# A change to a kernel

A Trainium2 kernel in Tile for eight cores. Each change is traced through the code before it is run; then its result is given, and at the end why.

## The inputs

From the reference program:

~~~python
D_MODEL = 1024
BATCH = 1
SEQ = 512
DEPTH = 1
HEAD_DIM = 64
NSA_HEADS = D_MODEL // (2 * HEAD_DIM)
NSA_KV_GROUPS = max(1, NSA_HEADS // 4)
NSA_HPG = NSA_HEADS // NSA_KV_GROUPS
NSA_CMP_LEN = 32
NSA_CMP_STRIDE = 16
NSA_CMP_HID = 128
NSA_SEL_BLOCK = 64
NSA_SEL_TOP = 16
NSA_WINDOW = 512
NSA_Q_CHUNK = 64
MOBA_HEADS = D_MODEL // (2 * HEAD_DIM)
MOBA_BLOCK = 256
MOBA_TOP = 3
MOBA_Q_CHUNK = 32
N_EXPERTS = 32
TOP_K = 4
D_FF = 1024
SWIGLU_LIMIT = 7.0
SWIGLU_ALPHA = 1.702
MOE_BLOCK = 128
EPS = 1e-6
NEG = -1e30
FORCE_SCORE = 1e4
NSA_W = NSA_HEADS * HEAD_DIM
NSA_KV_W = NSA_KV_GROUPS * HEAD_DIM
MOBA_W = MOBA_HEADS * HEAD_DIM
MIX_W = NSA_W + MOBA_W
IN_WIDTHS = (NSA_W, NSA_KV_W, NSA_KV_W, NSA_KV_W, NSA_KV_W, NSA_KV_W, NSA_KV_W,
             3 * NSA_HEADS, MOBA_W, MOBA_W, MOBA_W)
IN_W = sum(IN_WIDTHS)
kernel_name = 'hybrid_nsa_moba_moe_block'
_gather_blocks = jax.vmap(jax.vmap(lambda blocks, idx: blocks[idx]))
_drawn_inputs = setup_float32
def setup_float32(seed: int = 0) -> dict:
    key = jax.random.key(0)
    ks = jax.random.split(key, 21)
    n = jax.random.normal
    f32 = jnp.float32
    D = D_MODEL
    return {
        'x': n(ks[0], (BATCH, SEQ, D), f32),
        'c': n(ks[1], (BATCH, D), f32),
        'ada_w': n(ks[2], (DEPTH, D, 6 * D), f32) * (0.5 * D ** -0.5),
        'ada_b': n(ks[3], (DEPTH, 6 * D), f32) * 0.01,
        'ln1_g': 1.0 + 0.01 * n(ks[4], (DEPTH, D), f32),
        'ln2_g': 1.0 + 0.01 * n(ks[5], (DEPTH, D), f32),
        'w_in': n(ks[6], (DEPTH, D, IN_W), f32) * D ** -0.5,
        'nsa_q_gain': 1.0 + 0.01 * n(ks[7], (DEPTH, HEAD_DIM), f32),
        'nsa_k_gain': 1.0 + 0.01 * n(ks[8], (DEPTH, HEAD_DIM), f32),
        'nsa_cmp_pos': 0.1 * n(ks[9], (DEPTH, 2, NSA_CMP_LEN, HEAD_DIM), f32),
        'nsa_cmp_w1': n(ks[10], (DEPTH, 2, NSA_CMP_LEN * HEAD_DIM, NSA_CMP_HID), f32) * (NSA_CMP_LEN * HEAD_DIM) ** -0.5,
        'nsa_cmp_w2': n(ks[11], (DEPTH, 2, NSA_CMP_HID, HEAD_DIM), f32) * NSA_CMP_HID ** -0.5,
        'moba_q_gain': 1.0 + 0.01 * n(ks[12], (DEPTH, HEAD_DIM), f32),
        'moba_k_gain': 1.0 + 0.01 * n(ks[13], (DEPTH, HEAD_DIM), f32),
        'w_out': n(ks[14], (DEPTH, MIX_W, D), f32) * MIX_W ** -0.5,
        'router_w': n(ks[15], (DEPTH, D, N_EXPERTS), f32) * D ** -0.5,
        'router_b': 0.01 * n(ks[16], (DEPTH, N_EXPERTS), f32),
        'exp_w1': n(ks[17], (DEPTH, N_EXPERTS, D, 2 * D_FF), f32) * D ** -0.5,
        'exp_b1': 0.01 * n(ks[18], (DEPTH, N_EXPERTS, 2 * D_FF), f32),
        'exp_w2': n(ks[19], (DEPTH, N_EXPERTS, D_FF, D), f32) * D_FF ** -0.5,
        'exp_b2': 0.01 * n(ks[20], (DEPTH, N_EXPERTS, D), f32),
    }
def setup_float32(seed=0):
    import zlib
    import numpy as np
    out = dict(_drawn_inputs(seed))
    spreads = {}
    factors = {'ada_b': 3.58,
     'ln1_g': 8.0,
     'ln2_g': 4.694,
     'nsa_q_gain': 8.0,
     'nsa_k_gain': 8.0,
     'nsa_cmp_pos': 4.675,
     'moba_q_gain': 8.0,
     'moba_k_gain': 8.0,
     'router_b': 4.72,
     'exp_b1': 24.57,
     'exp_b2': 64.0}
    for name, (base, spread) in spreads.items():
        noise = np.random.default_rng([zlib.crc32(name.encode()), seed]).standard_normal(out[name].shape)
        drawn = base * np.exp(spread * noise) if base else spread * noise
        out[name] = jnp.asarray(drawn.astype(out[name].dtype))
    for name, factor in factors.items():
        out[name] = (out[name] * factor).astype(out[name].dtype)
    return out
def setup_inputs():
    return {k: jnp.asarray(v).astype(jnp.bfloat16) for k, v in setup_float32(0).items()}
~~~

## The kernel

This version passes the check below. Parts that the changes do not touch are left out, as marked.

~~~python
import numpy as np
import ml_dtypes
from contextlib import ExitStack
from concourse import bass, mybir
BF = mybir.dt.bfloat16
F32 = mybir.dt.float32
FH = mybir.dt.float16
I32 = mybir.dt.int32
ACT = mybir.ActivationFunctionType
ALU = mybir.AluOpType
AX = mybir.AxisListType
DEP = mybir.DependencyInfo(mybir.DependencyClass.Sync, mybir.DependencyReason.DATA)
GROUP = [list(range(8))]
ALL8 = ("core_a", "core_b", "hbm")
S, D, DFF, NE, EPC = 512, 1024, 1024, 32, 4
NEG = -30000.0
CAP = 128
C_ID, C_MQ, C_TRI, C_IOTA, C_CMQ, C_SEL16, C_SEL = 0, 128, 256, 384, 512, 636, 652
C_N = 908
KA = 3 * 512 + 31
WC = 579
def input_shard_spec():
    return {
        "exp_w1": (None, ALL8, None, None),
        "exp_b1": (None, ALL8, None),
        "exp_w2": (None, ALL8, None, None),
    }
# ... lines 28 to 62 left out
class Arena:
    def __init__(self, pool, start, size):
        self.pool, self.at, self.end = pool, start, start + size
    def tile(self, shape, dt, name):
        n = mybir.dt.size(dt)
        for s in shape[1:]:
            n *= s
        n = (n + 31) // 32 * 32
        assert self.at + n <= self.end, (name, self.at, n, self.end)
        t = self.pool.tile(shape, dt, name=name, offset=self.at)
        self.at += n
        return t
def kernel(tc, ins, outs):
# ... lines 76 to 83 left out
    KB = 1024
    E0 = 24 * KB
    W0 = 80 * KB
    NS = 6
    X0 = 176 * KB
    with ExitStack() as es:
        M = es.enter_context(tc.sbuf_pool(name="M", bufs=1))
        PS = es.enter_context(tc.psum_pool(name="PS", bufs=8))
        nb = [0]
        def bank(shape, dt=F32, name="bk"):
            nb[0] += 1
            return PS.tile(shape, dt, name=f"{name}{nb[0]}", tag="b")
        R0 = Arena(M, 0, E0)
        E = Arena(M, E0, W0 - E0)
        def slot_arena(i, n=1):
            return Arena(M, W0 + 16 * KB * i, 16 * KB * n)
        ident_t = R0.tile([128, 128], BF, "ident_t")
        C = R0.tile([128, C_N], BF, "C")
        ones = R0.tile([128, 128], BF, "ones")
        blk = R0.tile([128, 128], BF, "blk")
        identh = R0.tile([128, 128], FH, "identh")
        identf = R0.tile([128, 128], F32, "identf")
        epsn = {n: R0.tile([128, 1], F32, f"eps{n}") for n in (D, 64)}
        one1 = R0.tile([1, 1], FH, "one1")
        x2p = R0.tile([64, D], F32, "x2p")
        x2T = R0.tile([128, 8, 64], F32, "x2T")
        g2b = R0.tile([128, D], FH, "g2b")
        gown = R0.tile([64, NE], FH, "gown")
        GoT = R0.tile([NE, 64], FH, "GoT")
        b2s = R0.tile([NE, D], BF, "b2s")
        mod2 = R0.tile([128, 8, 4], FH, "mod2")
        h2all = R0.tile([128, 4, D], FH, "h2all")
        gall = R0.tile([128, 4, NE], FH, "gall")
        ge = R0.tile([128, 4, EPC], F32, "ge")
        mk = R0.tile([128, 4, EPC], BF, "mk")
        slot = R0.tile([128, 4, EPC], F32, "slot")
        cnti = R0.tile([1, EPC], I32, "cnti")
        ident = ident_t[:]
        EL = Arena(M, X0, 16 * KB)
        PR = EL.tile([128, 4, D], FH, "PR")
        ada1 = EL.tile([128, 8, 256], BF, "ada1")
        wo = EL.tile([128, D], BF, "wo")
        xown = EL.tile([64, D], BF, "xown")
        win = E.tile([128, 8, WC], BF, "win")
        hT = E.tile([128, 8, S], FH, "hT")
        xt = E.tile([128, 4, D], BF, "xt")
        cw1 = E.tile([128, 8, 128], BF, "cw1")
        wog = E.tile([128, D], FH, "wog")
        c8 = E.tile([8, 128], BF, "c8")
        cw2 = E.tile([128, 2, 64], BF, "cw2")
        gn = E.tile([3, 128], BF, "gn")
        lng = E.tile([16, 128], BF, "lng")
        posr = E.tile([8, 128], BF, "posr")
        adab = E.tile([1, 768], BF, "adab")
        rw = E.tile([128, 8, NE], BF, "rw")
        rb = E.tile([1, NE], BF, "rb")
        b1r = R0.tile([128, 128], BF, "b1r")
        rwf = E.tile([128, 8, NE], F32, "rwf")
        qTT = E.tile([68, 2 * S], FH, "qTT")
        kTT = E.tile([68, KA], FH, "kTT")
        V = E.tile([128, 4, 3, 64], FH, "V")
        neg1 = E.tile([128, 1], F32, "neg1")
        gates = E.tile([128, 4, 3], F32, "gates")
        pha = E.tile([128, 8, 64], FH, "pha")
        kcS = E.tile([128, S], FH, "kcS")
        cT = E.tile([128, 8], FH, "cT")
        cf = E.tile([128, 8], F32, "cf")
        ce = E.tile([128, 8], F32, "ce")
        mine1 = E.tile([128, 2], FH, "mine1")
        mine2 = E.tile([128, 4], FH, "mine2")
        mod1 = E.tile([128, 8, 2], FH, "mod1")
        ss = E.tile([128, 4], F32, "ss")
        rs = E.tile([128, 4], F32, "rs")
        lnT = E.tile([128, 16], F32, "lnT")
        gnT = E.tile([128, 3], F32, "gnT")
        posT = E.tile([128, 8], FH, "posT")
        aT = E.tile([128, 8], F32, "aT")
        bT = E.tile([128, 8], F32, "bT")
        A2T = E.tile([128, 8], F32, "A2T")
        cst = E.tile([64, NE], F32, "cst")
        sh2b = E.tile([64, D], FH, "sh2b")
        sh2T = E.tile([128, 8], F32, "sh2T")
        ea = E.at
        h, g = pid, pid // 4
        lh, dh = pid % 4 // 2, pid % 2
        lhg, dhg = pidg % 4 // 2, pidg % 2
        big = []
        def load(dst, src, depth=4, **kw):
            ins_ = nc.sync.dma_start(dst, src, **kw)
            if len(big) >= depth:
                tc.add_manual_dep(ins_.ins, big[-depth].ins.name, DEP, reason="shallow queue")
            big.append(ins_)
# ... lines 176 to 180 left out
        for k in range(0, 8, 4):
            load(ada1[:, k:k + 4, :], av[:, k:k + 4, bass.ds(pid * 256, 256)])
        nc.gpsimd.dma_start(adab[:, 0:256], ins["ada_b"][:, bass.ds(pidg * 256, 256)])
        nc.gpsimd.dma_start(adab[:, 256:768], ins["ada_b"][:, bass.ds(pidg * 512 + 2048, 512)])
        xv = ins["x"].rearrange("b (i p) d -> (b p) i d", p=128)
        for i in range(4):
# ... lines 187 to 193 left out
        def load_cw1():
            for c in range(2):
                cv_ = ins["nsa_cmp_w1"][0, c].rearrange("(h j q e d) n -> q h e d j n", h=2, j=8, q=2, e=2)
                for q in range(2):
                    r = 64 * c + 32 * q
                    load(cw1[r:r + 32, :, :], cv_[q, bass.ds(lh, 1), bass.ds(dh, 1)].rearrange("h e d j n -> (h e d) j n"))
        for n_, (dst, src, n) in enumerate(cols):
            if n_ == 4:
                load_cw1()
            load(win[:, :, dst:dst + n], wv[:, :, bass.ds(src, n)], allow_slow_non_contiguous=True)
        pieces = []
        def load_piece():
            n = len(pieces)
            e, part = divmod(n, 3)
            t = slot_arena(n % NS).tile([128, 8, 1024], BF, f"w{n}")
# ... lines 209 to 211 left out
            if n == 11:
                for j in range(4):
                    for q in range(2):
                        load(t[:, 4 * q:4 * q + 4, 256 * j:256 * j + 256], src[:, 4 * q:4 * q + 4, 256 * j:256 * j + 256])
            else:
                for q in range(8):
                    load(t[:, q, :], src[:, q, :])
            pieces.append(t)
        late = {}
        def late_loads():
            ada2 = late["ada2"] = Arena(M, E0 + 9280 + 8 * KB, 8 * KB).tile([128, 8, 512], BF, "ada2")
            for k in range(0, 8, 2):
                load(ada2[:, k:k + 2, :], av[:, k:k + 2, bass.ds(pid * 512 + 2048, 512)])
            wov = ins["w_out"].rearrange("l (s q p) c -> (l s) q p c", s=2, p=64)
            for s in range(2):
                load(wo[64 * s:64 * s + 64, :], wov[s, bass.ds(pid, 1)].rearrange("q p c -> (q p) c"))
            for _ in range(NS):
                load_piece()
        MAN = {mybir.EngineType.PE, mybir.EngineType.Activation, mybir.EngineType.DVE, mybir.EngineType.Pool}
# ... lines 231 to 241 left out
        nc.vector.memset(blk[64:128, 64:128], 1.0)
        nc.vector.memset(one1[:], 1.0)
        nc.vector.memset(b1r[:], 0.0)
        nc.vector.memset(neg1[:], -1.0)
        for r, c, nme in ((0, 0, "nsa_q_gain"), (0, 64, "moba_q_gain"), (1, 0, "nsa_k_gain"), (1, 64, "nsa_k_gain"),
                          (2, 0, "moba_k_gain"), (2, 64, "moba_k_gain")):
            nc.gpsimd.dma_start(gn[r:r + 1, c:c + 64], ins[nme][:, :])
        ea2 = ea + 2 * KB
        assert ea2 + 7 * KB <= W0, ea2
        wt = ones[:].unsqueeze(1).to_broadcast([128, 4, 128])
        pw = bank([128, S], name="pw")
        def warm(n):
            for _ in range(n):
                nc.tensor.matmul(pw[:].rearrange("p (a b) -> p a b", a=4), ones[:], wt, start=True, stop=True)
        def rsq(dst, src, n, p=128):
            nc.scalar.activation(dst, src, ACT.Ln, bias=epsn[n][0:p])
            nc.scalar.activation(dst, dst, ACT.Exp, scale=-0.5)
        warm(6)
        pt = bank([128, 8], BF)
        nc.tensor.transpose(pt[:], c8[:], ident[0:8, 0:8])
        nc.vector.tensor_copy(identh[:], ident)
        nc.vector.tensor_copy(cf[:], pt[:])
        nc.vector.tensor_scalar(ce[:], cf[:], -1.0, 80.0, ALU.mult, ALU.min)
        nc.scalar.activation(ce[:], ce[:], ACT.Exp)
        nc.vector.tensor_scalar_add(ce[:], ce[:], 1.0)
        nc.vector.reciprocal(ce[:], ce[:])
        nc.vector.tensor_mul(cT[:], cf[:], ce[:])
        def mod_part(w, off, mine, mod, n, sem):
            pm = bank([128, n])
            for c in range(n):
                for k in range(8):
                    nc.tensor.matmul(pm[:, c:c + 1], w[:, k, 128 * c:128 * c + 128], cT[:, k:k + 1], start=k == 0, stop=False)
                nc.tensor.matmul(pm[:, c:c + 1], adab[0:1, off + 128 * c:off + 128 * c + 128], one1[:], start=False, stop=True)
            nc.vector.tensor_copy(mine[:], pm[:])
            return cc.remote_dma_broadcast_einops(mod[:], mine[:], remote_sem=sem, repeat="R p c -> S p R c")
        warm(2)
        inc_mod1 = mod_part(ada1, 0, mine1, mod1, 2, s_mod1)
        warm(6)
        for c in range(2):
            pv_ = ins["nsa_cmp_pos"][0, c].rearrange("(h j q) d -> q h j d", h=2, q=2)
            for q in range(2):
                r = 64 * c + 32 * q
                nc.gpsimd.dma_start(posr[:, r:r + 32], pv_[q, bass.ds(lhg, 1), :, bass.ds(dhg * 32, 32)].rearrange("h j d -> (h j) d"))
        cc.wait_inc(s_mod1, inc_mod1, acquire=[mod1[:]])
        junk = [hT[:, 2 * b:2 * b + 2, :].rearrange("p a s -> p (a s)") for b in range(2)]
        for i in (0, 2):
            nc.scalar.activation(junk[0], xt[:, i, :], ACT.Square, accum_out=ss[:, i:i + 1])
            nc.vector.scalar_tensor_tensor(junk[1], xt[:, i + 1, :], 1.0, xt[:, i + 1, :], ALU.mult, ALU.mult, accum_out=ss[:, i + 1:i + 2])
        pt = bank([128, 16], BF)
        nc.tensor.transpose(pt[:], lng[:], ident[0:16, 0:16])
        nc.vector.tensor_copy(lnT[:], pt[:])
        m1 = mod1[:].rearrange("p r c -> p (r c)")
        nc.vector.scalar_tensor_tensor(aT[:], m1[:, 8:16], 1.0, lnT[:, 0:8], ALU.add, ALU.mult)
        nc.vector.tensor_copy(bT[:], m1[:, 0:8])
        rsq(rs[:], ss[:], D)
        warm(7)
        dx = [Arena(M, ea2 + KB * 5 + 256 * i, 256).tile([128, 128], FH, f"dx{i}") for i in range(4)]
        for i in range(4):
            nc.vector.tensor_scalar(dx[i][:], identh[:], rs[:, i:i + 1], 32.0, ALU.mult, ALU.mult)
        def ln1_chunk(k):
            ptx = bank([128, S], name="ptx")
            for i in range(4):
                nc.tensor.matmul(ptx[:, 128 * i:128 * i + 128], xt[:, i, 128 * k:128 * k + 128], dx[i][:], start=True, stop=True)
            if k % 2:
                nc.scalar.activation(hT[:, k, :], ptx[:], ACT.Identity, bias=bT[:, k:k + 1], scale=aT[:, k:k + 1])
            else:
                nc.vector.tensor_scalar(hT[:, k, :], ptx[:], aT[:, k:k + 1], bT[:, k:k + 1], ALU.mult, ALU.add)
        wD = Arena(M, ea, 2 * KB).tile([128, 8, 4, 32], BF, "wD")
# ... lines 310 to 314 left out
        nc.gpsimd.dma_start(cw2[:], ins["nsa_cmp_w2"].rearrange("l c p d -> p (l c) d"))
        def proj(lhsT, rows):
            pz = bank([rows, S], name="pz")
            for k in range(8):
                nc.tensor.matmul(pz[:], lhsT(k), hT[:, k, :], start=k == 0, stop=k == 7)
            return pz
# ... lines 321 to 323 left out
        W = 495
# ... lines 325 to 327 left out
        class Normed:
            def __init__(self, n, cols, outs_, gi):
                self.outs, self.gi, self.rows = outs_, gi, 64 * len(outs_)
                self.pz = proj(lambda k: win[:, k, cols:cols + self.rows], self.rows)
                ar = Arena(M, ea2 + 3 * KB * (n % 2), 3 * KB)
                self.sq = ar.tile([self.rows, S], BF, f"sq{n}")
                self.rr = ar.tile([self.rows, S], F32, f"rr{n}")
            def square(self):
                nc.scalar.activation(self.sq[:], self.pz[:], ACT.Square)
            def scale(self):
                rows = self.rows
                pss = bank([rows, S], name="pss")
                nc.tensor.matmul(pss[:], blk[0:rows, 0:rows], self.sq[:], start=True, stop=True)
                rsq(self.rr[:], pss[:], 64, rows)
                for b, dst in enumerate(self.outs):
                    r = slice(64 * b, 64 * b + 64)
                    nc.vector.scalar_tensor_tensor(dst[0:64, :], self.pz[r, :], gnT[r, self.gi:self.gi + 1], self.rr[r, :], ALU.mult, ALU.mult)
        pz = bank([128, S], name="pz")
        for k in range(10):
# ... lines 347 to 356 left out
        nc.vector.tensor_copy(kcS[0:32, 0:W], pz[0:32, bass.ds(lv, W)])
        nc.scalar.copy(kcS[32:64, 0:W], pz[32:64, bass.ds(la + 1, W)])
        nc.vector.tensor_copy(gnT[:], pt[:])
        nc.vector.tensor_copy(kcS[64:96, 0:W], pz[64:96, bass.ds(lv, W)])
        nc.scalar.copy(kcS[96:128, 0:W], pz[96:128, bass.ds(la + 1, W)])
        nc.vector.tensor_scalar_mul(gnT[:, 1:3], gnT[:, 1:3], 8.0)
        nc.vector.tensor_copy(posT[:], pt2[:])
# ... lines 364 to 373 left out
        CA = Arena(M, ea2 + 6 * KB, W0 - ea2 - 6 * KB)
        phs = CA.tile([128, 64], FH, "phs")
        for c in range(2):
            nc.vector.tensor_copy(phs[:, 32 * c:32 * c + 32], ph[c][:])
        inc_pha = cc.remote_dma_broadcast_einops(pha[:], phs[:], remote_sem=s_pha, repeat="R p c -> S p R c")
        nc.gpsimd.dma_start(rw[:], ins["router_w"].rearrange("l (k p) e -> (l p) k e", p=128))
        nc.gpsimd.dma_start(rb[:], ins["router_b"][:, :])
        for i in range(4):
            nc.gpsimd.dma_start(xown[16 * i:16 * i + 16, :], ins["x"][0, bass.ds(pidg * 16 + 128 * i, 16), :])
        nA.scale()
        nC.square()
        nB = Normed(2, 128, (kT[0], kT[1]), 1)
        nC.scale()
        nB.square()
        def vproj(i):
            pB = bank([128, 195], name="pB")
            for k in range(8):
                nc.tensor.matmul(pB[:], hT[:, k, 128 * i:128 * i + 128], win[:, k, 384:579], start=k == 0, stop=k == 7)
            nc.vector.tensor_copy(V[:, i, :, :].rearrange("p a d -> p (a d)"), pB[:, 0:192])
            nc.vector.tensor_scalar(gates[:, i, 0:3], pB[:, 192:195], -1.0, 80.0, ALU.mult, ALU.min)
        vproj(0)
        vproj(1)
        nB.scale()
        vproj(2)
        gf = gates[:]
        m2 = mod2[:].rearrange("p r c -> p (r c)")
        m2r = R0.tile([32, 128], FH, "m2r")
        def spread(off, j):
            pb = bank([128, 512], name="pb")
            for k in range(4):
                r = off + 4 * j + k
                nc.tensor.matmul(pb[:, 128 * k:128 * k + 128], identh[0:32, r:r + 1].to_broadcast([32, 128]), m2r[:], start=True, stop=True)
            return slice(512 * j, 512 * j + 512), pb
        AT = Arena(M, E0, 9280)
        osum = AT.tile([128, 4, 64], F32, "osum")
        ob = AT.tile([128, 4, 128], FH, "ob")
        oT = AT.tile([128, 4, 128], FH, "oT")
        st = AT.tile([128, 4, 16], F32, "st")
        PTR = [ea2 + 4 * KB, ea2 + 5 * KB, AT.at, AT.at + KB]
        Pp = Arena(M, E0 + 9280, 8 * KB).tile([128, 4, D], FH, "Pp")
        vcA = CA.tile([31, 64], FH, "vcA")
        hx = CA.tile([128, 64], F32, "hx")
        gx = CA.tile([128, 2, 31], F32, "gx")
        gu = CA.tile([128, 2, 31], F32, "gu")
        hid = CA.tile([128, 2, 31], FH, "hid")
        kcq = CA.tile([31, 64], F32, "kcq")
        kss = CA.tile([31, 1], F32, "kss")
        kcn = CA.tile([31, 64], FH, "kcn")
        att = ((qT[1], kT[2], 2), (qT[0], kT[0], 0), (qT[0], kT[1], 1))
        items = [(3, 0), (2, 0), (1, 0), (0, 0), None, (3, 1), (3, 2), (2, 1), (2, 2), (1, 1), (1, 2), (0, 1), (0, 2)]
        N = len(items)
        Ps, PTs, pos_, pss_ = {}, {}, {}, {}
        def stage_a(n):
            if items[n] is None:
                psc = pss_[n] = bank([128, 4, 31], name="psc")
                nc.tensor.matmul(psc[:].rearrange("p i n -> p (i n)"), ident, C[:, C_CMQ:C_CMQ + 124], start=True, stop=False, skip_group_check=True)
                for i in range(4):
                    nc.tensor.matmul(psc[:, i, :], qT[0][:, 128 * i:128 * i + 128], kTc, start=False, stop=i == 3, skip_group_check=True)
            else:
                i, a = items[n]
                q, k, _ = att[a]
                w = 128 * (i + 1)
                ps = pss_[n] = bank([128, w], name="ps")
                nc.tensor.matmul(ps[:], q[:, 128 * i:128 * i + 128], k[:, 0:w], start=True, stop=False, skip_group_check=True)
                nc.tensor.matmul(ps[:, w - 128:w], ident, C[:, C_MQ:C_MQ + 128], start=False, stop=True, skip_group_check=True)
        def stage_m(n):
            ar = Arena(M, ea2 + KB * (n % 4), KB)
            ps = pss_.pop(n)
            if items[n] is None:
                nc.vector.tensor_reduce(st[:, :, 3], ps[:], AX.X, ALU.max, negate=True)
                nc.vector.tensor_scalar_min(st[:, :, 3], st[:, :, 3], 20000.0)
                P = ar.tile([128, 4, 31], FH, f"P{n}")
                for i in range(4):
                    nc.scalar.activation(P[:, i, :], ps[:, i, :], ACT.Exp, bias=st[:, i, 3:4], accum_out=st[:, i, 7:8])
            else:
                i, a = items[n]
                P = ar.tile([128, 128 * (i + 1)], FH, f"P{n}")
                nc.vector.tensor_reduce(st[:, i, a:a + 1], ps[:], AX.X, ALU.max, negate=True)
                nc.scalar.activation(P[:], ps[:], ACT.Exp, bias=st[:, i, a:a + 1], accum_out=st[:, i, 4 + a:5 + a])
            Ps[n] = P
        def stage_b(n):
            P = Ps.pop(n)
            rows, w = (31, 512) if items[n] is None else (128, 128 * (items[n][0] + 1))
            PT = Arena(M, PTR[n % 4], KB).tile([rows, w], FH, f"PT{n}")
            ptp = bank([rows, w], FH, "ptp")
            for j in range(w // 128):
                src = P[:, j, :] if items[n] is None else P[:, 128 * j:128 * j + 128]
                nc.tensor.transpose(ptp[:, 128 * j:128 * j + 128], src, identh[:])
            if n % 2 == 0:
                nc.vector.tensor_copy(PT[:], ptp[:])
            else:
                nc.scalar.copy(PT[:], ptp[:])
            PTs[n] = PT
        def stage_c(n):
            PT = PTs.pop(n)
            if items[n] is None:
                pos_["c"] = poc = bank([128, 4, 64], name="poc")
                for i in range(4):
                    nc.tensor.matmul(poc[:, i, :], PT[:, 128 * i:128 * i + 128], vcA[:], start=True, stop=True)
                nc.vector.tensor_scalar_max(st[:, :, 11], st[:, :, 7], 1e-20)
                nc.vector.reciprocal(st[:, :, 11], st[:, :, 11])
                nc.vector.tensor_mul(st[:, :, 11], st[:, :, 11], gates[:, :, 0])
                nc.vector.tensor_mul(osum[:], poc[:], st[:, :, 11:12].to_broadcast([128, 4, 64]))
                return
            i, a = items[n]
            po = bank([128, 64], name="po")
            for j in range(i + 1):
                nc.tensor.matmul(po[:], PT[:, 128 * j:128 * j + 128], V[:, j, att[a][2], :], start=j == 0, stop=j == i)
            rc = st[:, i, 8 + a:9 + a]
            nc.vector.reciprocal(rc, st[:, i, 4 + a:5 + a])
            if a:
                nc.vector.tensor_mul(rc, rc, gates[:, i, a:a + 1])
            if a == 0:
                nc.scalar.mul(ob[:, i, 64:128], po[:], rc)
            else:
                dst = osum[:, i, :] if a == 1 else ob[:, i, 0:64]
                nc.vector.scalar_tensor_tensor(dst, po[:], rc, osum[:, i, :], ALU.mult, ALU.add)
        def fin_b(i):
            pto = bank([128, 128], FH, "pto")
            nc.tensor.transpose(pto[:], ob[:, i, :], identh[:])
            nc.scalar.copy(oT[:, i, :], pto[:])
        def fin_c(i):
            for j in range(2):
                sl = slice(512 * j, 512 * j + 512)
                pp = bank([128, 512], name="pp")
                nc.tensor.matmul(pp[:], oT[:, i, :], wog[:, sl], start=True, stop=True)
                if j:
                    nc.scalar.copy(Pp[:, i, sl], pp[:])
                else:
                    nc.vector.tensor_copy(Pp[:, i, sl], pp[:])
            o_sent.append(cc.remote_dma_broadcast_einops(PR[:, i, :], Pp[:, i, :], remote_sem=s_pr, rearrange="R (S t) c -> S (R t) c"))
        def cmp0():
            cc.wait_inc(s_pha, inc_pha, acquire=[pha[:]])
            nc.vector.tensor_reduce(hx[:], pha[:, bass.ds(gv, 4), :].rearrange("p r c -> p c r"), AX.X, ALU.add)
            for c in range(2):
                nc.vector.tensor_scalar(gx[:, c, :], hx[:, 32 * c:32 * c + 31], hx[:, 32 * c + 31:32 * c + 32], None, ALU.add)
            nc.vector.tensor_mul(gu[:], gx[:], gx[:])
            nc.vector.tensor_scalar(gu[:], gu[:], 0.044715, 1.0, ALU.mult, ALU.add)
            nc.vector.tensor_mul(gu[:], gu[:], gx[:])
            nc.vector.tensor_scalar(gu[:], gu[:], -2.0 * 0.7978845608028654, 80.0, ALU.mult, ALU.min)
        def cmp1():
            nc.scalar.activation(gu[:], gu[:], ACT.Exp)
            nc.vector.tensor_scalar_add(gu[:], gu[:], 1.0)
            nc.vector.reciprocal(gu[:], gu[:])
            nc.vector.tensor_mul(hid[:], gu[:], gx[:])
        def cmp2():
            pk = pos_["pk"] = bank([31, 2, 64], name="pk")
            for c in range(2):
                nc.tensor.matmul(pk[:, c, :], hid[:, c, :], cw2[:, c, :], start=True, stop=True)
            nc.scalar.activation(kcq[:], pk[:, 0, :], ACT.Square, accum_out=kss[:])
            rsq(kss[:], kss[:], 64, 31)
        def cmp3():
            pk = pos_["pk"]
            nc.vector.tensor_scalar_mul(kcn[:], pk[:, 0, :], kss[:])
            nc.vector.tensor_copy(vcA[:], pk[:, 1, :])
        def cmp4():
            pkt = bank([64, 31], FH, "pkt")
            nc.tensor.transpose(pkt[:], kcn[:], identh[0:31, 0:31])
            nc.vector.tensor_scalar_mul(kTc[0:64, :], pkt[:], gnT[0:64, 1:2])
        def mod_a():
            cc.wait_inc(s_mod2, pos_["m2"], acquire=[mod2[:]])
            pm2 = bank([32, 128], FH, "pm2")
            nc.tensor.transpose(pm2[:], m2, identh[:])
            nc.vector.tensor_copy(m2r[:], pm2[:])
            nc.gpsimd.tensor_scalar(A2T[:], m2[:, 16:24], 1.0, 32.0, ALU.add, ALU.mult)
            nc.gpsimd.tensor_mul(A2T[:], A2T[:], lnT[:, 8:16])
            nc.gpsimd.tensor_copy(sh2T[:], m2[:, 8:16])
        def mod_b(j):
            sl, pb = spread(0, j)
            nc.vector.tensor_mul(wog[:, sl], pb[:], wo[:, sl])
        def mod_c():
            nc.gpsimd.tensor_copy(rwf[:], rw[:])
            nc.gpsimd.dma_start(b1r[0:64, :], ins["exp_b1"].rearrange("l e (c p) -> (l e c) p", p=128))
            nc.gpsimd.dma_start(b2s[:], ins["exp_b2"].rearrange("l e d -> (l e) d"))
        def mod_d(j):
            sl, pb = spread(8, j)
            (nc.vector.tensor_copy, nc.scalar.copy)[j](sh2b[:, sl], pb[0:64, :])
        def mod2_send():
            pos_["m2"] = mod_part(late["ada2"], 256, mine2, mod2, 4, s_mod2)
        def gate_exp():
            nc.scalar.activation(gf, gf, ACT.Exp)
            nc.vector.tensor_scalar_add(gf, gf, 1.0)
            nc.vector.reciprocal(gf, gf)
        c_step = {items[n]: n + 4 for n in range(N)}
        extra = {0: [lambda: vproj(3), cmp0], 1: [mod2_send, cmp1, gate_exp], 2: [cmp2], 3: [cmp3, cmp4], 6: [mod_a],
                 7: [lambda: mod_b(0)], 8: [lambda: mod_b(1)], 9: [mod_c]}
        free = 0
        for i in (3, 2, 1, 0):
            s0 = max(free, c_step[(i, 2)])
            for d, f in enumerate((fin_b, fin_c)):
                extra.setdefault(s0 + d, []).append(lambda i=i, f=f: f(i))
            free = s0 + 1
        o_sent = []
        for n in range(max(max(extra), N + 4) + 1):
            if n < N:
                stage_a(n)
                warm(1)
            if 0 <= n - 3 < N:
                stage_b(n - 3)
            if 0 <= n - 4 < N:
                stage_c(n - 4)
            if 0 <= n - 1 < N:
                stage_m(n - 1)
            for f in extra.get(n, []):
                f()
        L = Arena(M, E0, 9280 + 8 * KB)
        x2a = L.tile([128, 8, 64], F32, "x2a")
        h2x = L.tile([64, D], FH, "h2x")
        sq2 = L.tile([128, 8, 64], BF, "sq2")
        x2h = L.tile([128, 8, 64], FH, "x2h")
        r2 = L.tile([64, 1], F32, "r2")
        lg = L.tile([64, NE], F32, "lg")
        m8 = L.tile([64, 8], F32, "m8")
        nm = L.tile([64, 1], F32, "nm")
        ex = L.tile([64, NE], F32, "ex")
        gs = L.tile([64, 1], F32, "gs")
# ... lines 590 to 592 left out
        for k in range(8):
            nc.tensor.matmul(pcs[:], sh2T[:, k:k + 1].to_broadcast([128, 64]), rwf[:, k, :], start=k == 0, stop=False)
        nc.tensor.matmul(pcs[:], ones[0:1, 0:64], rb[:], start=False, stop=True)
        nc.vector.tensor_copy(cst[:], pcs[:])
        px2 = bank([128, 8, 64], name="px2")
        for k in range(8):
            nc.tensor.matmul(px2[:, k, :], xown[:, 128 * k:128 * k + 128], ident[0:64, 0:64], start=k == 0, stop=False, skip_group_check=True)
        warm(6)
        cc.wait_inc(s_pr, sum(o_sent), acquire=[PR[:]])
        for i in (3, 2, 1, 0):
            for k in range(8):
                nc.tensor.matmul(px2[:, k, 16 * i:16 * i + 16], PR[:, i, 128 * k:128 * k + 128], C[:, C_SEL16:C_SEL16 + 16], start=False, stop=True, skip_group_check=True)
        nc.scalar.activation(sq2[:], px2[:], ACT.Square)
        nc.vector.tensor_mul(x2a[:], px2[:], A2T[:].unsqueeze(2).to_broadcast([128, 8, 64]))
        nc.scalar.copy(x2h[:], x2a[:])
        pss = bank([64, 1], name="pss2")
        for k in range(8):
# ... lines 610 to 615 left out
        for j in range(2):
            pt = bank([64, 4, 128], FH, name="pt2")
            for k in range(4):
                nc.tensor.transpose(pt[:, k, :], x2h[:, 4 * j + k, :], identh[:])
            pts.append(pt)
        nc.vector.scalar_tensor_tensor(lg[:], pl[:], r2[:], cst[:], ALU.mult, ALU.add)
        nc.vector.max(m8[:], lg[:])
        nc.vector.tensor_scalar_mul(nm[:], m8[:, 0:1], -1.0)
        nc.scalar.activation(ex[:], lg[:], ACT.Exp, bias=nm[:])
        nc.scalar.copy(x2T[:], px2[:])
        def h2_half(j):
            nc.vector.scalar_tensor_tensor(h2x[:, 512 * j:512 * j + 512], pts[j][:].rearrange("p k n -> p (k n)"), r2[:],
                                           sh2b[:, 512 * j:512 * j + 512], ALU.mult, ALU.add)
        h2_half(0)
        nc.vector.scalar_tensor_tensor(ex[:], lg[:], m8[:, 3:4], ex[:], ALU.is_ge, ALU.mult, accum_out=gs[:])
        nc.vector.reciprocal(gs[:], gs[:])
        nc.vector.tensor_scalar_mul(gown[:], ex[:], gs[:])
        inc_g = cc.remote_dma_broadcast_einops(gall[:], gown[:], remote_sem=s_g, repeat="R (i t) c -> S (R t) i c", sizes={"i": 4})
# ... lines 634 to 640 left out
        E = Arena(M, E0, W0 - E0)
        XT = E.tile([128, EPC, 8, 128], BF, "XT")
        GT = E.tile([128, EPC, 4, 128], FH, "GT")
        Y = E.tile([128, EPC, D], FH, "Y")
        us = [E.tile([128, 2, 8, 128], F32, f"u{b}") for b in range(2)]
        sg = E.tile([128, 8, 128], F32, "sg")
        hhs = [E.tile([128, 8, 128], FH, f"hh{b}") for b in range(2)]
        sel = E.tile([128, EPC, 4, 128], BF, "sel")
        selg = E.tile([128, 4, 128], FH, "selg")
# ... lines 650 to 660 left out
        def shapes(e):
            for eng in (nc.tensor, nc.vector):
                n = eng.value_load(cnti[0:1, e:e + 1], min_val=1, max_val=CAP)
                r0, r1 = eng.shape_register(2 * e), eng.shape_register(2 * e + 1)
                if eng is nc.tensor:
                    eng.move_shape([r0, r1], [[(1, n)], [(0, n)]])
                    sh_pe[e], sh_bc[e] = r0, r1
                else:
                    eng.move_shape([r0], [[(1, n), (128, 4)]])
                    sh_ve[e] = r0
        def make_sel(e):
            for i in range(4):
                nc.vector.tensor_scalar(sel[:, e, i, :], C[:, C_IOTA:C_IOTA + 128], slot[:, i, e:e + 1], None, ALU.is_equal)
        def gather(e):
            for q in range(2):
                px = bank([128, 4, 128], name="pxd")
                for kk in range(4):
                    k = 4 * q + kk
                    for i in range(4):
                        nc.tensor.matmul(px[:, kk, :].shape_from_register(sh_pe[e]), h2all[:, i, 128 * k:128 * k + 128],
                                         sel[:, e, i, :].shape_from_register(sh_pe[e]), start=i == 0, stop=i == 3)
                nc.vector.tensor_copy(XT[:, e, 4 * q:4 * q + 4, :].shape_from_register(sh_ve[e]), px[:].shape_from_register(sh_ve[e]))
        def make_gt(e):
            for i in range(4):
                nc.vector.tensor_scalar(selg[:, i, :], sel[:, e, i, :], ge[:, i, e:e + 1], None, ALU.mult)
            pg = bank([128, 512], FH, "pg")
            for i in range(4):
                nc.tensor.transpose(pg[:, 128 * i:128 * i + 128], selg[:, i, :], identh[:])
            nc.scalar.copy(GT[:, e, :, :].rearrange("p i t -> p (i t)"), pg[:])
# ... lines 690 to 709 left out
        def down(e, hh, sl):
            n = sl.stop - sl.start
            py = bank([128, n], name="py")
            for k in range(8):
                nc.tensor.matmul(py[:], hh[:, k, :], pieces[3 * e + 2][:, k, sl], start=k == 0, stop=k == 7)
            nc.vector.tensor_mul(Y[:, e, sl], py[:], g2b[:, sl])
# ... lines 716 to 723 left out
        XA = Arena(M, X0, 16 * KB)
        NQ, CW = 4, 256
        PR2 = [XA.tile([128, 4, CW], FH, f"PR2{j}") for j in range(NQ)]
        allo = [XA.tile([128, 4, CW], BF, f"allo{j}") for j in range(NQ)]
        nc.vector.tensor_scalar_mul(ge[:], own, 1.0 / 1.702)
        for e in range(EPC):
# ... lines 730 to 756 left out
            if e == 2:
                TA = slot_arena(0, 2)
                Pacc = TA.tile([128, 4, D], FH, "Pacc")
# ... lines 760 to 766 left out
        P2 = [TA.tile([128, 4, CW], FH, f"P2{j}") for j in range(NQ)]
        fin = [TA.tile([64, CW], BF, f"fin{j}") for j in range(NQ)]
# ... lines 769 to 771 left out
            def partial(j):
                sl = slice(CW * j, CW * j + CW)
                pf = [bank([128, 2, CW], name="pfl") for _ in range(2)]
                for i in range(4):
                    nc.tensor.matmul(pf[i // 2][:, i % 2, :], identh[:], Pacc[:, i, sl], start=i % 2 == 0, stop=False, skip_group_check=True)
                down(3, hh, sl)
                for i in range(4):
                    nc.tensor.matmul(pf[i // 2][:, i % 2, :], GT[:, 3, i, :], Y[:, 3, sl], start=False, stop=True, skip_group_check=True)
                nc.vector.tensor_copy(P2[j][:, 0:2, :], pf[0][:])
                nc.scalar.copy(P2[j][:, 2:4, :], pf[1][:])
                incs[j] = cc.remote_dma_broadcast_einops(PR2[j][:], P2[j][:], remote_sem=cc.sems[2 * j], rearrange="R (S t) i c -> S (R t) i c")
            def reduce_chunk(j):
                sl = slice(CW * j, CW * j + CW)
                cc.wait_inc(cc.sems[2 * j], incs[j], acquire=[PR2[j][:]])
                po = bank([64, CW], name="pored")
                for i in range(4):
                    nc.tensor.matmul(po[:], C[:, C_SEL + 64 * i:C_SEL + 64 * i + 64], PR2[j][:, i, :], start=i == 0, stop=i == 3)
                nc.vector.tensor_add(fin[j][:], po[:], x2p[:, sl])
                incs[4 + j] = cc.remote_dma_broadcast_einops(allo[j][:], fin[j][:], remote_sem=cc.sems[2 * j + 1], repeat="R (i t) c -> S (R t) i c", sizes={"i": 4})
            def store(j):
                cc.wait_inc(cc.sems[2 * j + 1], incs[4 + j], acquire=[allo[j][:]])
                nc.sync.dma_start(ov[:, :, CW * j:CW * j + CW], allo[j][:])
# ... lines 794 to 802 left out
~~~

## The check

Each version is built for the chip and then run in the instruction-level simulator with its race detector on. The run must end, and the outputs must be finite and agree with the reference within bounds. A version can fail by a data race, a semaphore race, a deadlock, NaN or inf, wrong values, a read of memory that it has not written, or a refusal by the build. The simulator fills memory that was never written with NaN and refuses most reads of bytes that still belong to an earlier tile. Tile gives a tile its slot at its first write; tiles of one tag take their slots in the order in which the code first writes them, while other ready work may be reordered; a deadlock over slots is found when the kernel is built.

## Change 1, to the kernel above

~~~diff
--- before.py
+++ after.py
@@ -142,7 +142,7 @@
         qTT = E.tile([68, 2 * S], FH, "qTT")
         kTT = E.tile([68, KA], FH, "kTT")
         V = E.tile([128, 4, 3, 64], FH, "V")
-        neg1 = E.tile([128, 1], F32, "neg1")
+        one128 = E.tile([128, 1], F32, "one128")
         gates = E.tile([128, 4, 3], F32, "gates")
         pha = E.tile([128, 8, 64], FH, "pha")
         kcS = E.tile([128, S], FH, "kcS")
@@ -242,7 +242,7 @@
         nc.vector.memset(blk[64:128, 64:128], 1.0)
         nc.vector.memset(one1[:], 1.0)
         nc.vector.memset(b1r[:], 0.0)
-        nc.vector.memset(neg1[:], -1.0)
+        nc.vector.memset(one128[:], 1.0)
         for r, c, nme in ((0, 0, "nsa_q_gain"), (0, 64, "moba_q_gain"), (1, 0, "nsa_k_gain"), (1, 64, "nsa_k_gain"),
                           (2, 0, "moba_k_gain"), (2, 64, "moba_k_gain")):
             nc.gpsimd.dma_start(gn[r:r + 1, c:c + 64], ins[nme][:, :])
@@ -391,10 +391,6 @@
                 nc.tensor.matmul(pB[:], hT[:, k, 128 * i:128 * i + 128], win[:, k, 384:579], start=k == 0, stop=k == 7)
             nc.vector.tensor_copy(V[:, i, :, :].rearrange("p a d -> p (a d)"), pB[:, 0:192])
             nc.vector.tensor_scalar(gates[:, i, 0:3], pB[:, 192:195], -1.0, 80.0, ALU.mult, ALU.min)
-        vproj(0)
-        vproj(1)
-        nB.scale()
-        vproj(2)
         gf = gates[:]
         m2 = mod2[:].rearrange("p r c -> p (r c)")
         m2r = R0.tile([32, 128], FH, "m2r")
@@ -404,12 +400,11 @@
                 r = off + 4 * j + k
                 nc.tensor.matmul(pb[:, 128 * k:128 * k + 128], identh[0:32, r:r + 1].to_broadcast([32, 128]), m2r[:], start=True, stop=True)
             return slice(512 * j, 512 * j + 512), pb
-        AT = Arena(M, E0, 9280)
-        osum = AT.tile([128, 4, 64], F32, "osum")
-        ob = AT.tile([128, 4, 128], FH, "ob")
+        AT = Arena(M, ea, 2 * KB)
         oT = AT.tile([128, 4, 128], FH, "oT")
         st = AT.tile([128, 4, 16], F32, "st")
-        PTR = [ea2 + 4 * KB, ea2 + 5 * KB, AT.at, AT.at + KB]
+        sd = AT.tile([128, 4, 31], F32, "sd")
+        PTR = [ea2 + 4 * KB, ea2 + 5 * KB, E0, E0 + KB]
         Pp = Arena(M, E0 + 9280, 8 * KB).tile([128, 4, D], FH, "Pp")
         vcA = CA.tile([31, 64], FH, "vcA")
         hx = CA.tile([128, 64], F32, "hx")
@@ -420,10 +415,12 @@
         kss = CA.tile([31, 1], F32, "kss")
         kcn = CA.tile([31, 64], FH, "kcn")
         att = ((qT[1], kT[2], 2), (qT[0], kT[0], 0), (qT[0], kT[1], 1))
-        items = [(3, 0), (2, 0), (1, 0), (0, 0), None, (3, 1), (3, 2), (2, 1), (2, 2), (1, 1), (1, 2), (0, 1), (0, 2)]
+        items = [(3, 0), (2, 0), (1, 0), (0, 0), (3, 1), (3, 2), (2, 1), None, (2, 2), (1, 1), (1, 2), (0, 1), (0, 2)]
         N = len(items)
-        Ps, PTs, pos_, pss_ = {}, {}, {}, {}
-        def stage_a(n):
+        Ps, PTs, pos_, pss_, pts_ = {}, {}, {}, {}, {}
+        poT = bank([128, 4, 128], name="poT")
+        begun = set()
+        def stage_s(n):
             if items[n] is None:
                 psc = pss_[n] = bank([128, 4, 31], name="psc")
                 nc.tensor.matmul(psc[:].rearrange("p i n -> p (i n)"), ident, C[:, C_CMQ:C_CMQ + 124], start=True, stop=False, skip_group_check=True)
@@ -436,63 +433,76 @@
                 ps = pss_[n] = bank([128, w], name="ps")
                 nc.tensor.matmul(ps[:], q[:, 128 * i:128 * i + 128], k[:, 0:w], start=True, stop=False, skip_group_check=True)
                 nc.tensor.matmul(ps[:, w - 128:w], ident, C[:, C_MQ:C_MQ + 128], start=False, stop=True, skip_group_check=True)
-        def stage_m(n):
+        def stage_max(n):
+            ps = pss_[n]
+            if items[n] is None:
+                nc.vector.tensor_reduce(st[:, :, 3], ps[:], AX.X, ALU.max)
+                nc.vector.tensor_scalar_max(st[:, :, 3], st[:, :, 3], -20000.0)
+                nc.vector.tensor_tensor(sd[:], ps[:], st[:, :, 3:4].to_broadcast([128, 4, 31]), ALU.subtract)
+            else:
+                i, a = items[n]
+                nc.vector.tensor_reduce(st[:, i, a:a + 1], ps[:], AX.X, ALU.max, negate=True)
+        def stage_exp(n):
             ar = Arena(M, ea2 + KB * (n % 4), KB)
             ps = pss_.pop(n)
             if items[n] is None:
-                nc.vector.tensor_reduce(st[:, :, 3], ps[:], AX.X, ALU.max, negate=True)
-                nc.vector.tensor_scalar_min(st[:, :, 3], st[:, :, 3], 20000.0)
                 P = ar.tile([128, 4, 31], FH, f"P{n}")
-                for i in range(4):
-                    nc.scalar.activation(P[:, i, :], ps[:, i, :], ACT.Exp, bias=st[:, i, 3:4], accum_out=st[:, i, 7:8])
+                nc.scalar.activation(P[:], sd[:], ACT.Exp)
             else:
                 i, a = items[n]
                 P = ar.tile([128, 128 * (i + 1)], FH, f"P{n}")
-                nc.vector.tensor_reduce(st[:, i, a:a + 1], ps[:], AX.X, ALU.max, negate=True)
                 nc.scalar.activation(P[:], ps[:], ACT.Exp, bias=st[:, i, a:a + 1], accum_out=st[:, i, 4 + a:5 + a])
             Ps[n] = P
-        def stage_b(n):
+        def stage_rc(n):
+            if items[n] is None:
+                nc.vector.tensor_reduce(st[:, :, 7], Ps[n][:], AX.X, ALU.add)
+                nc.vector.tensor_scalar_max(st[:, :, 7], st[:, :, 7], 1e-20)
+                nc.vector.reciprocal(st[:, :, 11], st[:, :, 7])
+                nc.vector.tensor_mul(st[:, :, 11], st[:, :, 11], gates[:, :, 0])
+            else:
+                i, a = items[n]
+                nc.vector.reciprocal(st[:, i, 8 + a:9 + a], st[:, i, 4 + a:5 + a])
+        def stage_norm(n):
+            P = Ps[n]
+            if items[n] is None:
+                nc.vector.tensor_mul(P[:], P[:], st[:, :, 11:12].to_broadcast([128, 4, 31]))
+            else:
+                i, a = items[n]
+                rc = st[:, i, 8 + a:9 + a]
+                if a:
+                    nc.vector.tensor_scalar(P[:], P[:], rc, gates[:, i, a:a + 1], ALU.mult, ALU.mult)
+                else:
+                    nc.vector.tensor_scalar_mul(P[:], P[:], rc)
+        def stage_t(n):
             P = Ps.pop(n)
             rows, w = (31, 512) if items[n] is None else (128, 128 * (items[n][0] + 1))
-            PT = Arena(M, PTR[n % 4], KB).tile([rows, w], FH, f"PT{n}")
-            ptp = bank([rows, w], FH, "ptp")
+            ptp = pts_[n] = bank([rows, w], FH, "ptp")
             for j in range(w // 128):
                 src = P[:, j, :] if items[n] is None else P[:, 128 * j:128 * j + 128]
                 nc.tensor.transpose(ptp[:, 128 * j:128 * j + 128], src, identh[:])
-            if n % 2 == 0:
+        def stage_copy(n):
+            ptp = pts_.pop(n)
+            PT = PTs[n] = Arena(M, PTR[n % 4], KB).tile(list(ptp.shape), FH, f"PT{n}")
+            if n in DVE_COPY:
                 nc.vector.tensor_copy(PT[:], ptp[:])
             else:
                 nc.scalar.copy(PT[:], ptp[:])
-            PTs[n] = PT
-        def stage_c(n):
+        def first(rows):
+            r = rows not in begun
+            begun.add(rows)
+            return r
+        def stage_pv(n):
             PT = PTs.pop(n)
             if items[n] is None:
-                pos_["c"] = poc = bank([128, 4, 64], name="poc")
-                for i in range(4):
-                    nc.tensor.matmul(poc[:, i, :], PT[:, 128 * i:128 * i + 128], vcA[:], start=True, stop=True)
-                nc.vector.tensor_scalar_max(st[:, :, 11], st[:, :, 7], 1e-20)
-                nc.vector.reciprocal(st[:, :, 11], st[:, :, 11])
-                nc.vector.tensor_mul(st[:, :, 11], st[:, :, 11], gates[:, :, 0])
-                nc.vector.tensor_mul(osum[:], poc[:], st[:, :, 11:12].to_broadcast([128, 4, 64]))
+                nc.tensor.matmul(poT[0:64, :, :].rearrange("p i t -> p (i t)"), vcA[:], PT[:], start=first(0), stop=True, skip_group_check=True)
                 return
             i, a = items[n]
-            po = bank([128, 64], name="po")
+            r = 0 if a else 64
             for j in range(i + 1):
-                nc.tensor.matmul(po[:], PT[:, 128 * j:128 * j + 128], V[:, j, att[a][2], :], start=j == 0, stop=j == i)
-            rc = st[:, i, 8 + a:9 + a]
-            nc.vector.reciprocal(rc, st[:, i, 4 + a:5 + a])
-            if a:
-                nc.vector.tensor_mul(rc, rc, gates[:, i, a:a + 1])
-            if a == 0:
-                nc.scalar.mul(ob[:, i, 64:128], po[:], rc)
-            else:
-                dst = osum[:, i, :] if a == 1 else ob[:, i, 0:64]
-                nc.vector.scalar_tensor_tensor(dst, po[:], rc, osum[:, i, :], ALU.mult, ALU.add)
+                nc.tensor.matmul(poT[r:r + 64, i, :], V[:, j, att[a][2], :], PT[:, 128 * j:128 * j + 128], start=first(r), stop=j == i, skip_group_check=True)
+        def fin_a(i):
+            (nc.vector.tensor_copy if i % 2 else nc.scalar.copy)(oT[:, i, :], poT[:, i, :])
         def fin_b(i):
-            pto = bank([128, 128], FH, "pto")
-            nc.tensor.transpose(pto[:], ob[:, i, :], identh[:])
-            nc.scalar.copy(oT[:, i, :], pto[:])
-        def fin_c(i):
             for j in range(2):
                 sl = slice(512 * j, 512 * j + 512)
                 pp = bank([128, 512], name="pp")
@@ -506,26 +516,26 @@
             cc.wait_inc(s_pha, inc_pha, acquire=[pha[:]])
             nc.vector.tensor_reduce(hx[:], pha[:, bass.ds(gv, 4), :].rearrange("p r c -> p c r"), AX.X, ALU.add)
             for c in range(2):
-                nc.vector.tensor_scalar(gx[:, c, :], hx[:, 32 * c:32 * c + 31], hx[:, 32 * c + 31:32 * c + 32], None, ALU.add)
-            nc.vector.tensor_mul(gu[:], gx[:], gx[:])
-            nc.vector.tensor_scalar(gu[:], gu[:], 0.044715, 1.0, ALU.mult, ALU.add)
-            nc.vector.tensor_mul(gu[:], gu[:], gx[:])
-            nc.vector.tensor_scalar(gu[:], gu[:], -2.0 * 0.7978845608028654, 80.0, ALU.mult, ALU.min)
+                nc.gpsimd.tensor_scalar(gx[:, c, :], hx[:, 32 * c:32 * c + 31], hx[:, 32 * c + 31:32 * c + 32], None, ALU.add)
+            nc.gpsimd.tensor_mul(gu[:], gx[:], gx[:])
+            nc.gpsimd.tensor_scalar(gu[:], gu[:], 0.044715, 1.0, ALU.mult, ALU.add)
+            nc.gpsimd.tensor_mul(gu[:], gu[:], gx[:])
+            nc.gpsimd.tensor_scalar(gu[:], gu[:], -2.0 * 0.7978845608028654, 43.0, ALU.mult, ALU.min)
         def cmp1():
             nc.scalar.activation(gu[:], gu[:], ACT.Exp)
-            nc.vector.tensor_scalar_add(gu[:], gu[:], 1.0)
-            nc.vector.reciprocal(gu[:], gu[:])
-            nc.vector.tensor_mul(hid[:], gu[:], gx[:])
+            nc.scalar.activation(gu[:], gu[:], ACT.Ln, bias=one128[:])
+            nc.scalar.activation(gu[:], gu[:], ACT.Exp, scale=-1.0)
+            nc.gpsimd.tensor_mul(hid[:], gu[:], gx[:])
         def cmp2():
             pk = pos_["pk"] = bank([31, 2, 64], name="pk")
             for c in range(2):
                 nc.tensor.matmul(pk[:, c, :], hid[:, c, :], cw2[:, c, :], start=True, stop=True)
             nc.scalar.activation(kcq[:], pk[:, 0, :], ACT.Square, accum_out=kss[:])
             rsq(kss[:], kss[:], 64, 31)
+            nc.vector.tensor_copy(vcA[:], pk[:, 1, :])
         def cmp3():
             pk = pos_["pk"]
             nc.vector.tensor_scalar_mul(kcn[:], pk[:, 0, :], kss[:])
-            nc.vector.tensor_copy(vcA[:], pk[:, 1, :])
         def cmp4():
             pkt = bank([64, 31], FH, "pkt")
             nc.tensor.transpose(pkt[:], kcn[:], identh[0:31, 0:31])
@@ -554,26 +564,30 @@
             nc.scalar.activation(gf, gf, ACT.Exp)
             nc.vector.tensor_scalar_add(gf, gf, 1.0)
             nc.vector.reciprocal(gf, gf)
-        c_step = {items[n]: n + 4 for n in range(N)}
-        extra = {0: [lambda: vproj(3), cmp0], 1: [mod2_send, cmp1, gate_exp], 2: [cmp2], 3: [cmp3, cmp4], 6: [mod_a],
-                 7: [lambda: mod_b(0)], 8: [lambda: mod_b(1)], 9: [mod_c]}
+        DVE_COPY = {9, 10, 11, 12}
+        c_step = {items[n]: n + 5 for n in range(N)}
+        extra = {0: [lambda: vproj(0), nB.scale, cmp0], 1: [mod2_send, lambda: vproj(1)], 2: [lambda: vproj(2), cmp1], 3: [lambda: vproj(3)],
+                 4: [cmp2, gate_exp], 5: [cmp3, mod_a], 6: [cmp4], 7: [lambda: mod_b(0), mod_c], 8: [lambda: mod_b(1)]}
         free = 0
         for i in (3, 2, 1, 0):
-            s0 = max(free, c_step[(i, 2)])
-            for d, f in enumerate((fin_b, fin_c)):
+            s0 = max(free, c_step[(i, 2)], c_step[None])
+            for d, f in enumerate((fin_a, fin_b)):
                 extra.setdefault(s0 + d, []).append(lambda i=i, f=f: f(i))
             free = s0 + 1
         o_sent = []
-        for n in range(max(max(extra), N + 4) + 1):
-            if n < N:
-                stage_a(n)
-                warm(1)
-            if 0 <= n - 3 < N:
-                stage_b(n - 3)
-            if 0 <= n - 4 < N:
-                stage_c(n - 4)
-            if 0 <= n - 1 < N:
-                stage_m(n - 1)
+        def at(f, n):
+            if 0 <= n < N:
+                f(n)
+        for n in range(max(max(extra), N + 5) + 1):
+            at(stage_s, n)
+            at(stage_max, n - 1)
+            at(stage_rc, n - 2)
+            at(stage_t, n - 3)
+            at(stage_copy, n - 4)
+            at(stage_exp, n - 1)
+            at(stage_norm, n - 2)
+            at(stage_pv, n - 5)
+            warm(1)
             for f in extra.get(n, []):
                 f()
         L = Arena(M, E0, 9280 + 8 * KB)
~~~

### Trace

1. Hunks in order.
 - `neg1` becomes `one128`: same shape and place in E, memset 1.0.
 - `vproj(0..2)` and `nB.scale()` leave the straight line for `extra`.
 - `AT` moves from E0 to `ea` (2 KB), loses `osum`/`ob`, gains `sd`; `PTR[2:4]` become E0 and E0+KB.
 - `items` puts `None` at index 7. One new bank, `poT`, and a set `begun`.
 - The stages split into s, max, exp, rc, norm, t, copy, pv; PV is now produced transposed into `poT`.
 - `fin_a` copies `poT` to `oT`; `fin_b` is the old `fin_c`.
 - `cmp0`/`cmp1` move to Pool and ACT; the `vcA` copy moves to `cmp2`.
 - `extra`, `c_step` and the loop order change. No semaphore is added or removed.

2. Names. Where could `neg1`, `osum`, `ob`, `pto` or `poc` still be read? No printed line after the change reads them; left-out lines cannot be judged. `DVE_COPY` is a local set before the loop calls `stage_copy`. `one128` is written by `nc.vector.memset(one128[:], 1.0)` long before `cmp1` reads it as `bias=one128[:]`. `sd` is filled whole by the `tensor_tensor` in `stage_max(7)` before `stage_exp(7)`.

3. Space of `AT`. `oT` 4·128·2 = 1024; `st` 4·16·4 = 256; `sd` 4·31·4 = 496, rounded to 512. The sum 1792 is within 2048, and `CA` begins at ea2+6 KB, so the arenas do not meet. The earlier tenant is `wD`, 8·4·32·2 = 2048 bytes at `ea`. Its reading lines are left out; its place, before the projections and the `ph` work, is ahead of `st`'s first write at trip 1. Tile makes that write wait for the older tile's accessors.

4. E0 region. `win` takes 8·579·2 = 9264, padded to 9280 bytes. Can PT2 at E0 overwrite `win` too soon? The last printed `win` read is `vproj(3)` at trip 3; `stage_copy(2)` runs at trip 6. `Pp` lies over `hT`, first written by `fin_b(3)` at trip 13, also after `vproj(3)`. Both closed.

5. P slots against nB. `nB` (n=2) holds sq and rr in ea2..ea2+3 KB. `nB.scale` runs in trip 0; P0 at ea2 is first written by `stage_exp(0)` in trip 1. `nB.scale` writes kT[0], kT[1], first used by item 4, (3,1), at trip 4. Items 0 to 3 use qT[1] and kT[2], from scales already called. P_n: exp n+1, norm n+2, transpose n+3; P_{n+4} is written at n+5. PT_n: copy n+4, pv n+5; the same slot is rewritten at n+8. No slot is reused early.

6. Inputs on time. V[:, 0..3] are complete at trip 3; pv(0) at trip 5 needs all four for i=3. `gates` are raw until `gate_exp` at trip 4, which follows `vproj(3)`; first gate use is norm(4) at trip 6, then rc(7) at trip 9. kTc is written by `cmp4` at trip 6 and read by `stage_s(7)` at trip 7. `vcA` is written at trip 4, read at pv(7), trip 12. `wog` is written at trips 7 and 8 and read at trip 13. `mod2_send` at 1 precedes `mod_a` at 5, so the s_mod2 wait keeps its send ahead of it.

7. `poT` accumulation. Is a partial sum lost when bits are cleared? For rows 64..127, pv(0) j=0 gets `first(64)` = True and j=1..3 False; pv(1..3) use other columns, whose bits are clear, so their j=0 overwrites and later j add. For rows 0..63, pv(4) j=0 clears quadrants 0 and 1, then sums i=3; pv(5) adds into i=3; pv(6) overwrites then adds in i=2; pv(7), `None`, adds on columns 2 and 3 and overwrites columns 0 and 1; pv(8..12) add. As the Trainium skill's PSUM page states, the clear covers the bank over the quadrants written, so the second half's start leaves rows 64..127 alone. Those sums are complete by trip 8 anyway.

8. Could PE work be reordered so that pv(6) precedes the clearing matmul of pv(4)? Same-bank TensorE pairs within one tensor keep queue order under Tile, so the clear remains first.

9. Reads of `poT`. `fin_a` times: c_step for (3,2) is 10, `None` 12, (2,2) 13, (1,2) 15, (0,2) 17. So i=3 at 12, after pv(7) in the same trip; i=2 at 13 after pv(8); i=1 at 15; i=0 at 17. Every column is complete in both halves. PE writes of other columns and the ACT/DVE reads share a bank, which the Trainium skill's PSUM page names a collision; Tile serialises two engines on one bank of a tensor, so no collision follows.

10. Meaning. `V[:, j, ...]` is [128 keys, 64], PT is [keys, 128 queries], out [64, 128]; for `None`, [31,64] against [31,512] gives [64,512]. The old `ob` had the NSA sum in columns 0:64 and MoBA in 64:128, then a transpose; rows 0:64 and 64:128 of `poT` match `oT`. Scaling a P row by rc·gate before the transpose equals scaling the output row afterwards.

11. Empty compressed rows: max near -30000 is clamped to -20000, sd near -10000, exp 0; the sum becomes 1e-20, reciprocal 1e20 in F32, and 0·1e20·gate = 0. No NaN. For valid rows sd is at most 0.

12. `cmp1`: gu is capped at 43, e^43 ≈ 4.7e18, ln(1+e^43) ≈ 43, exp(-43) is finite. For very negative gu the chain gives 1. This is 1/(1+e^u), as before.

13. Legality. The Pool operands hx, gx, gu, hid are all SBUF. `stage_max(7)` has one PSUM input, ps, with st in SBUF. The two pointer scalars rc and gates are both F32. `stage_rc(7)` reduces FH into F32 st. Matmul outputs start at partition 0 or 64; `poT` is exactly 2 KB.

14. Bank count. `pw` stays, `poT` from trip 5 to 17. In a trip: ps_n, ps_{n-1}, ptp_{n-4}, ptp_{n-3}, which makes six; `pk` from 4 to 5 makes seven, and by `pm2` in trip 5 the older ps and ptp have their last reads already coded. From trip 13 `pp` adds one or two, while ps and ptp dwindle. At trip 0: pw, nB.pz, ps0, pB, pss. Never more than eight, and each awaited release comes earlier in code, so no slot cycle forms.

15. Weighing. No fault was followed to a failure. The riskiest new access is `None`'s start=False matmul over all of `poT[0:64]`, half accumulating and half overwriting; `start=first(0)` shared with `first(r)`, plus queue order, closes it. What remains is the unseen use of `wD` and of removed names. The forecast is a pass.

Verdict before the run: it passes the check (chance of passing: 86 in 100).

### Result

The version passed the check.

## Why change 1 passed

A near version deadlocked:

~~~text
concourse.bass_interp.DeadlockException: Deadlock detected!
Tile st_529 (needed by I-573, InstTensorReduce from kernel.py::444) is waiting for a slot of tag 'offset=25600 bytes=256 bufs=1 align_bytes=32' of pool 'M' (bufs=1); live tiles on the bytes of that tag's free slots: win_130.
Tile w6_1451 (needed by I-1452, InstDMACopy from kernel.py::172) is waiting for a slot of tag 'offset=81920 bytes=16384 bufs=1 align_bytes=32' of pool 'M' (bufs=1); all of that tag's slots are held by w0_370.
If the tiles on a line above must be live at the same time, raise bufs= for their tag or give some of them another tag.
[cut]
~~~

From that version to this one:

~~~diff
--- before.py
+++ after.py
@@ -401,9 +401,9 @@
                 nc.tensor.matmul(pb[:, 128 * k:128 * k + 128], identh[0:32, r:r + 1].to_broadcast([32, 128]), m2r[:], start=True, stop=True)
             return slice(512 * j, 512 * j + 512), pb
-        AT = Arena(M, E0, 9280)
+        AT = Arena(M, ea, 2 * KB)
         oT = AT.tile([128, 4, 128], FH, "oT")
         st = AT.tile([128, 4, 16], F32, "st")
         sd = AT.tile([128, 4, 31], F32, "sd")
-        PTR = [ea2 + 4 * KB, ea2 + 5 * KB, AT.at, AT.at + KB]
+        PTR = [ea2 + 4 * KB, ea2 + 5 * KB, E0, E0 + KB]
         Pp = Arena(M, E0 + 9280, 8 * KB).tile([128, 4, D], FH, "Pp")
         vcA = CA.tile([31, 64], FH, "vcA")
@@ -521,5 +521,5 @@
             nc.gpsimd.tensor_scalar(gu[:], gu[:], 0.044715, 1.0, ALU.mult, ALU.add)
             nc.gpsimd.tensor_mul(gu[:], gu[:], gx[:])
-            nc.gpsimd.tensor_scalar(gu[:], gu[:], -2.0 * 0.7978845608028654, 80.0, ALU.mult, ALU.min)
+            nc.gpsimd.tensor_scalar(gu[:], gu[:], -2.0 * 0.7978845608028654, 43.0, ALU.mult, ALU.min)
         def cmp1():
             nc.scalar.activation(gu[:], gu[:], ACT.Exp)
~~~

The place most likely to break was where `st` lives. `stage_max(0)` first writes it in trip 1, while `win` is now read by `vproj(1)` to `vproj(3)` in trips 1 to 3. In this version `AT = Arena(M, ea, 2 * KB)` puts `st` on bytes outside `win`, so for its bytes that write waits, by the printed lines, only for `wD`, whose left-out reads are likely earlier.

The near version had `AT = Arena(M, E0, 9280)`. `st` began at 24576 + 1024 = 25600, the offset in the message, inside `win_130`. The message names that pair; the rest of the ring is likely, from the code. `win` is freed only after `vproj(3)`. Its `pB` shares tag `b` with `ptp` of item 0, which `stage_t(0)` writes earlier in trip 3. That transpose needs P0, and `stage_exp(0)` takes `st` as bias, so `st` waits on itself. The rule, from the check's description, is that tiles of one tag are first written in code order.

`PTR[2]` at E0 is harmless: `stage_copy(2)` comes in trip 6, after `vproj(3)`. In the kernel before the change `vproj(3)` ran in trip 0, ahead of every `ptp`, so `st`, then at E0 + 3072 and also inside `win`, was safe. The `w6_1451` wait is likely a consequence.

On a chip. No chip run of this version is shown, and a pass in the simulator leaves that open.

The trace in hindsight. The forecast was right. Steps 3, 4 and 14 decided it: `st` no longer shares bytes with `win`, PT2 comes after `vproj(3)`, and awaited releases come earlier in code. Steps 3 and 4 asked about overwriting and order of use, and step 14 about banks; none followed the chain from `vproj(3)` through tag `b` back to `st`, the ring the near version closed. Steps 2, 3, 5 and 11 rested partly on left-out lines: removed names, `wD`'s reads, the q and k outputs, and the mask values. The pass settles those doubts for the simulator.

To carry over. When reads of a large tile move later into a pipelined loop, check every tile placed on its bytes: if the late reader's PSUM tile follows, in the same tag, a tile that depends on the new occupant, the build deadlocks.
